# Encoder layer step with two FFNs, gated convolution and latent-compressed attention

A Trainium2 kernel in Tile, and a series of changes to it. Each change is traced through the code, then its result is given.

The kernel keeps the gained activations as split pairs `xh` and `xl` and streams every weight block except `wkv` through `wblock`: a DMA into `raw`, then a ScalarE copy and a VectorE subtraction into `hi` and `lo`. `mm3` forms each product of split pairs with three TensorE matmuls into PSUM. The first FFN accumulates into `y`; the mixing stage expands four heads at a time into `K`, `Vh`, `Vl` and `Q`, runs scores, a max-shifted softmax and values per head (the sample rows' values per group), then a three-tap convolution, and spills both branches to DRAM. The last stage gates and projects the branches, adds the residual and runs the second FFN. Tiles live in pools with a fixed slot count per tag, and the framework derives semaphores from the recorded reads and writes of each tile.

## The inputs

The reference program's inputs, by name, type and shape:

~~~text
x_prompt: float32 [1, 512, 1024]
x_sample: float32 [1, 32, 1024]
cache_conv: float32 [1, 1, 2, 1024]
cache_kv_latent: float32 [1, 1, 256, 128]
cache_k_rope: float32 [1, 1, 256, 32]
meta_tokens: float32 [16, 1024]
ffn1_norm: float32 [1, 1024]
ffn1_w_gate: float32 [1, 1024, 2816]
ffn1_w_up: float32 [1, 1024, 2816]
ffn1_w_down: float32 [1, 2816, 1024]
mix_norm: float32 [1, 1024]
w_in_all: float32 [1, 1024, 5664]
conv_w: float32 [1, 3, 1024]
w_conv_out: float32 [1, 1024, 1024]
q_a_norm: float32 [1, 384]
w_uq: float32 [1, 384, 1536]
kv_a_norm: float32 [1, 128]
w_ukv: float32 [1, 128, 2048]
q_norm: float32 [1, 96]
k_norm: float32 [1, 96]
w_mla_out: float32 [1, 1024, 1024]
w_out_all: float32 [1, 1024, 1024]
ffn2_norm: float32 [1, 1024]
ffn2_w_gate: float32 [1, 1024, 2816]
ffn2_w_up: float32 [1, 1024, 2816]
ffn2_w_down: float32 [1, 2816, 1024]
~~~

## The kernel

This version passes the check below.

~~~python
from contextlib import ExitStack
import numpy as np
import concourse.bacc as bacc
import concourse.bass as bass
import concourse.tile as tile
from concourse import mybir
from concourse._compat import with_exitstack
from concourse.bass_utils import run_bass_kernel_spmd
from concourse.masks import make_identity
F32 = mybir.dt.float32
F32R = mybir.dt.float32r
I32 = mybir.dt.int32
AF = mybir.ActivationFunctionType
ALU = mybir.AluOpType
AX = mybir.AxisListType
PSUM = bass.MemoryType.PSUM
DRAM = bass.MemoryType.DRAM
P = 128
D = 1024
KD = D // P
META, SAMP, SEQ, PAST = 16, 32, 512, 256
MS = META + SAMP
T = MS + SEQ
L = SAMP + SEQ
FF = 2816
NF = FF // P
HEADS, NOPE, ROPE, QK, VD = 16, 64, 32, 96, 64
HALF = ROPE // 2
QLORA, KVL = 384, 128
KQ = QLORA // P
EPS = 1e-6
CHUNK = 64
NQ = SEQ // P
G = 4
NG = HEADS // G
OB, OC, OV = 0, D, 2 * D
OQ = 3 * D
OKV = OQ + QLORA
OGC = OKV + KVL + ROPE
OGM = OGC + D
KEYS = PAST + SAMP + META + SEQ
KP = PAST + SAMP
QP = 96
QW = QP + SAMP + SEQ
NEG = -1e30
WMAX = 1152
@with_exitstack
def encoder_step(ctx: ExitStack, tc: tile.TileContext, i, o, dbg=None):
    nc = tc.nc
    V, S, PE, GP = nc.vector, nc.scalar, nc.tensor, nc.gpsimd
    def dma(out, in_):
        return nc.sync.dma_start(out, in_)
    def f(ap):
        return ap.bitcast(F32)
    gp = ctx.enter_context(tc.tile_pool(name="glob", bufs=1))
    wp = ctx.enter_context(tc.tile_pool(name="wts", bufs=3))
    dp = ctx.enter_context(tc.tile_pool(name="spill", bufs=1, space=DRAM))
    ident = gp.tile([P, P], F32, tag="ident", name="ident")
    make_identity(nc, ident)
    ones = gp.tile([P, 1], F32, tag="ones", name="ones")
    GP.memset(ones, 1.0)
    cT = gp.tile([P, 72], F32, tag="cT", name="cT")
    gkv = gp.tile([P, KVL], F32, tag="gkv", name="gkv")
    cs = gp.tile([P, 5, 2, HALF], F32, tag="cs", name="cs")
    xh = gp.tile([P, KD, T], F32R, tag="xh", name="xh")
    xl = gp.tile([P, KD, T], F32R, tag="xl", name="xl")
    r1 = gp.tile([P, 5], F32, tag="r1", name="r1")
    r2 = gp.tile([P, 5], F32, tag="r2", name="r2")
    r3 = gp.tile([P, 5], F32, tag="r3", name="r3")
    gqk = gp.tile([P, 2], F32, tag="gqk", name="gqk")
    y_dram = dp.tile([KD, P, T], F32, tag="y_dram", name="y_dram")
    cy_dram = dp.tile([KD, P, L], F32, tag="cy_dram", name="cy_dram")
    at_dram = dp.tile([KD, P, L], F32, tag="at_dram", name="at_dram")
    G1, GM, G2, GQA, CW, CC = 0, 8, 16, 24, 27, 51
    def split(hi, lo, src):
        S.copy(hi, src)
        V.tensor_sub(lo, src, f(hi))
    def wblock(srcs):
        raw = wp.tile([P, WMAX], F32, tag="wr", name="wr")
        hi = wp.tile([P, WMAX], F32R, tag="wh", name="wh")
        lo = wp.tile([P, WMAX], F32R, tag="wl", name="wl")
        pos = 0
        views = []
        for src in srcs:
            k, c = src.shape[0] // P, src.shape[1]
            dma(
                raw[:, pos : pos + k * c].rearrange("p (k c) -> p k c", c=c),
                src.rearrange("(k p) c -> p k c", p=P),
            )
            views.append(
                tuple(
                    t[:, pos : pos + k * c].rearrange("p (k c) -> p k c", c=c)
                    for t in (hi, lo)
                )
            )
            pos += k * c
        split(hi[:, :pos], lo[:, :pos], raw[:, :pos])
        return views
    def mm3(out, a, b, start, stop):
        PE.matmul(out, a[0], b[0], start=start, stop=False)
        PE.matmul(out, a[0], b[1], start=False, stop=False)
        PE.matmul(out, a[1], b[0], start=False, stop=stop)
    def rsqrt(pool, out, v, n, tag):
        sh = list(v.shape)
        a = pool.tile(sh, F32, tag=tag + "a", name=tag + "a")
        b = pool.tile(sh, F32, tag=tag + "b", name=tag + "b")
        V.tensor_scalar(
            out.bitcast(I32), v.bitcast(I32), -0.5, 1597463007.0, op0=ALU.mult, op1=ALU.add
        )
        for _ in range(3):
            V.tensor_mul(a, out, out)
            V.scalar_tensor_tensor(b, a, -0.5, v, op0=ALU.mult, op1=ALU.mult)
            V.scalar_tensor_tensor(out, b, 1.5, out, op0=ALU.add, op1=ALU.mult)
    def spread(psum, rstd, R, n_ms, meta_first):
        for t in range(5):
            ps = psum.tile([P, 512], F32, tag="acc", name="spread")
            n = P if t < 4 else n_ms
            PE.matmul(
                ps[:, :n],
                rstd[:n, t : t + 1].to_broadcast([n, P]),
                ident[:n, :n],
                start=True,
                stop=True,
            )
            if t < 4:
                V.tensor_copy(R[:, MS + t * P : MS + (t + 1) * P], ps[:, :P])
            elif meta_first:
                V.tensor_copy(R[:, :MS], ps[:, :MS])
            else:
                V.tensor_copy(R[:, META:MS], ps[:, :SAMP])
                if n_ms > SAMP:
                    V.tensor_copy(R[:, :META], ps[:, SAMP:MS])
    def halves(ap, lo=0):
        n = (T - lo) // 2
        return ap[:, lo:].rearrange("p (h n) -> p h n", n=n)
    def ffn(pool, psum, wg, wu, wd, lo, y, R, chunks, done):
        n = (T - lo) // 2
        Rv = halves(R, lo)
        cols = [slice(lo + j * n, lo + (j + 1) * n) for j in range(2)]
        f0 = 0
        for c, nf in enumerate(chunks):
            ah = pool.tile([P, max(chunks), T], F32R, tag="ah", name="ah")
            al = pool.tile([P, max(chunks), T], F32R, tag="al", name="al")
            for j in range(nf):
                fc = slice((f0 + j) * P, (f0 + j + 1) * P)
                acc = []
                for w in (wg, wu):
                    ((wh, wl),) = wblock([w[:, fc]])
                    ps = psum.tile([P, 2, 512], F32, tag="acc", name="gu")
                    for k in range(KD):
                        for q in range(2):
                            mm3(
                                ps[:, q, :n],
                                (wh[:, k], wl[:, k]),
                                (xh[:, k, cols[q]], xl[:, k, cols[q]]),
                                k == 0,
                                k == KD - 1,
                            )
                    acc.append(ps)
                tg = pool.tile([P, 2, n], F32, tag="tg", name="tg", bufs=2)
                V.tensor_mul(tg, acc[0][:, :, :n], Rv)
                sg = pool.tile([P, 2, n], F32, tag="sg", name="sg", bufs=2)
                S.activation(sg, tg, AF.Silu)
                tu = pool.tile([P, 2, n], F32, tag="tu", name="tu", bufs=2)
                V.tensor_mul(tu, acc[1][:, :, :n], Rv)
                V.tensor_mul(tu, tu, sg)
                S.copy(halves(ah[:, j], lo), tu)
                V.tensor_sub(halves(al[:, j], lo), tu, f(halves(ah[:, j], lo)))
            for m in range(KD):
                ((wh, wl),) = wblock([wd[f0 * P : (f0 + nf) * P, m * P : (m + 1) * P]])
                ps = psum.tile([P, 2, 512], F32, tag="acc", name="dn")
                for j in range(nf):
                    for q in range(2):
                        mm3(
                            ps[:, q, :n],
                            (wh[:, j], wl[:, j]),
                            (ah[:, j, cols[q]], al[:, j, cols[q]]),
                            j == 0,
                            j == nf - 1,
                        )
                V.scalar_tensor_tensor(
                    halves(y[:, m], lo), ps[:, :, :n], 0.5, halves(y[:, m], lo),
                    op0=ALU.mult, op1=ALU.add,
                )
                if c == len(chunks) - 1:
                    done(m)
            f0 += nf
    def gained(m, ysrc, gain, lo, sq, tmp):
        g = cT[:, gain + m : gain + m + 1]
        S.activation(xh[:, m, lo:], ysrc, AF.Identity, scale=g)
        V.scalar_tensor_tensor(
            xl[:, m, lo:], ysrc, g, f(xh[:, m, lo:]), op0=ALU.mult, op1=ALU.subtract
        )
        if m == 0:
            GP.tensor_mul(sq[:, lo:], ysrc, ysrc)
        else:
            GP.tensor_mul(tmp[:, lo:], ysrc, ysrc)
            GP.tensor_add(sq[:, lo:], sq[:, lo:], tmp[:, lo:])
    def norm_stats(pool, psum, sq, rstd, meta):
        ps = psum.tile([P, 2, 512], F32, tag="acc", name="stat")[:, 0]
        ms = pool.tile([P, 5], F32, tag="ms", name="ms")
        V.memset(ms, 1.0)
        for t in range(4):
            PE.matmul(
                ps[:, t : t + 1], sq[:, MS + t * P : MS + (t + 1) * P], ones,
                start=True, stop=True,
            )
        if meta:
            sqm = pool.tile([P, MS], F32, tag="sqm", name="sqm")
            GP.tensor_copy(sqm[:, :SAMP], sq[:, META:MS])
            GP.tensor_copy(sqm[:, SAMP:], sq[:, :META])
            PE.matmul(ps[:MS, 4:5], sqm, ones, start=True, stop=True)
        else:
            PE.matmul(ps[:SAMP, 4:5], sq[:, META:MS], ones, start=True, stop=True)
        V.tensor_scalar(ms[:, :4], ps[:, :4], 1.0 / D, EPS, op0=ALU.mult, op1=ALU.add)
        n = MS if meta else SAMP
        V.tensor_scalar(ms[:n, 4:5], ps[:n, 4:5], 1.0 / D, EPS, op0=ALU.mult, op1=ALU.add)
        rsqrt(pool, rstd, ms, 5, "nr")
    def spread2(psum, rstd, R, n=MS):
        for t in range(5):
            if t % 2 == 0:
                ps = psum.tile([P, 2, 512], F32, tag="acc", name="spread")
            m = P if t < 4 else n
            PE.matmul(
                ps[:, t % 2, :m], rstd[:m, t : t + 1].to_broadcast([m, P]), ident[:m, :m],
                start=True, stop=True,
            )
            if t < 4:
                V.tensor_copy(R[:, MS + t * P : MS + (t + 1) * P], ps[:, t % 2, :P])
            else:
                V.tensor_copy(R[:, META:MS], ps[:, t % 2, :SAMP])
                if n > SAMP:
                    V.tensor_copy(R[:, :META], ps[:, t % 2, SAMP:MS])
    kvt = gp.tile([P, 5, KVL + ROPE], F32, tag="kvt", name="kvt")
    R1 = gp.tile([P, T], F32, tag="R", name="R1", bufs=2)
    with ExitStack() as es:
        pool = es.enter_context(tc.tile_pool(name="ffn1", bufs=1))
        y = pool.tile([P, KD, T], F32, tag="y", name="y")
        R2 = gp.tile([P, T], F32, tag="R", name="R2", bufs=2)
        yms = pool.tile([P, KD, MS], F32, tag="yms", name="yms")
        sq = pool.tile([P, T], F32, tag="sq", name="sq")
        tmp = pool.tile([P, T], F32, tag="sqt", name="sqt")
        with tc.tile_pool(name="ps0", bufs=8, space=PSUM) as psum:
            xp = pool.tile([P, 4, D], F32, tag="ah", name="xp")
            xm = pool.tile([P, D], F32, tag="al", name="xm")
            craw = pool.tile([P, P], F32, tag="craw", name="craw")
            for s, n, r in (
                (i["ffn1_norm"], 8, G1), (i["mix_norm"], 8, GM), (i["ffn2_norm"], 8, G2),
                (i["q_a_norm"], 3, GQA),
            ):
                dma(craw[r : r + n], s.rearrange("o (k p) -> (o k) p", p=P))
            dma(craw[CW : CW + 24], i["conv_w"].rearrange("o j (k p) -> (o j k) p", p=P))
            dma(craw[CC : CC + 16], i["cache_conv"].rearrange("o b j (k p) -> (o b j k) p", p=P))
            dma(xm[:META], i["meta_tokens"])
            dma(xm[META:MS], i["x_sample"][0])
            for t in range(4):
                dma(xp[:, t], i["x_prompt"][0, t * P : (t + 1) * P])
            qkr = pool.tile([2, QK], F32, tag="qkr", name="qkr")
            dma(qkr[0:1], i["q_norm"])
            dma(qkr[1:2], i["k_norm"])
            dma(gkv, i["kv_a_norm"].to_broadcast([P, KVL]))
            dma(cs, i["c_rope"])
            ps = psum.tile([P, 512], F32, tag="acc", name="pc")
            PE.transpose(ps[:, : CC + 16], craw[: CC + 16], ident[: CC + 16, : CC + 16])
            V.tensor_copy(cT[:, : CC + 16], ps[:, : CC + 16])
            ps = psum.tile([P, 512], F32, tag="acc", name="pc")
            PE.transpose(ps[:QK, :2], qkr, ident[:2, :2])
            V.tensor_copy(gqk[:QK], ps[:QK, :2])
            ss = pool.tile([P, 5], F32, tag="ss", name="ss")
            V.memset(ss, 1.0)
            for q in range(2):
                c0, c1 = ((0, 304), (304, 560))[q]
                for k in range(KD):
                    ps = psum.tile([P, 512], F32, tag="acc", name="px")
                    kc = slice(k * P, (k + 1) * P)
                    if q == 0:
                        PE.transpose(ps[:, :MS], xm[:MS, kc], ident[:MS, :MS])
                    for j in range(2):
                        t = 2 * q + j
                        off = MS + t * P - c0
                        PE.transpose(ps[:, off : off + P], xp[:, t, kc], ident)
                    src = ps[:, : c1 - c0]
                    g = cT[:, G1 + k : G1 + k + 1]
                    S.activation(xh[:, k, c0:c1], src, AF.Identity, scale=g)
                    V.scalar_tensor_tensor(
                        xl[:, k, c0:c1], src, g, f(xh[:, k, c0:c1]),
                        op0=ALU.mult, op1=ALU.subtract,
                    )
                    V.tensor_copy(y[:, k, c0:c1], src)
            for t in range(5):
                junk = pool.tile([P, D], F32, tag="junk", name="junk")
                src = xp[:, t] if t < 4 else xm[:MS]
                n = P if t < 4 else MS
                S.activation(junk[:n], src, AF.Square, accum_out=ss[:n, t : t + 1])
            ms = pool.tile([P, 5], F32, tag="ms", name="ms")
            V.tensor_scalar(ms, ss, 1.0 / D, EPS, op0=ALU.mult, op1=ALU.add)
            rsqrt(pool, r1, ms, 5, "nr")
            spread(psum, r1, R1, MS, True)
        with tc.tile_pool(name="ps1", bufs=4, space=PSUM) as psum:
            def done(m):
                dma(y_dram[m], y[:, m])
                V.tensor_copy(yms[:, m, :SAMP], y[:, m, META:MS])
                V.tensor_copy(yms[:, m, SAMP:], y[:, m, :META])
                gained(m, y[:, m], GM, 0, sq, tmp)
            ffn(
                pool, psum, i["ffn1_w_gate"][0], i["ffn1_w_up"][0], i["ffn1_w_down"][0],
                0, y, R1, (8, 8, 6), done,
            )
            norm_stats(pool, psum, sq, r2, True)
            wkv = pool.tile([P, KD, KVL + ROPE], F32, tag="wkv", name="wkv")
            dma(wkv, i["w_in_all"][0, :, OKV:OGC].rearrange("(k p) c -> p k c", p=P))
            for k in range(KD):
                V.tensor_scalar_mul(wkv[:, k], wkv[:, k], cT[:, GM + k : GM + k + 1])
            V.memset(kvt[:, 4], 0.0)
            for t in range(5):
                if t % 2 == 0:
                    ps = psum.tile([P, 2, 512], F32, tag="acc", name="kv")
                n = P if t < 4 else MS
                out = ps[:n, t % 2, : KVL + ROPE]
                for k in range(KD):
                    lhs = y[:, k, MS + t * P : MS + (t + 1) * P] if t < 4 else yms[:, k]
                    PE.matmul(out, lhs, wkv[:, k], start=k == 0, stop=k == KD - 1)
                S.copy(kvt[:n, t], out)
            spread2(psum, r2, R2)
    with ExitStack() as es:
        pool = es.enter_context(tc.tile_pool(name="mix", bufs=1))
        psum = es.enter_context(tc.tile_pool(name="ps2", bufs=3, space=PSUM))
        def acc():
            return psum.tile([P, 512], F32, tag="acc", name="acc")
        def tps():
            return psum.tile([P, 512], F32, tag="t", name="t")
        RR = pool.tile([P, T], F32, tag="RR", name="RR")
        GP.tensor_mul(RR, R2, R2)
        sqw = pool.tile([P, 7 * G * NOPE], F32, tag="sqw", name="sqw", bufs=1)
        kpe = pool.tile([P, 7, ROPE], F32, tag="kpe", name="kpe")
        pc = pool.tile([P, 2, KVL], F32, tag="pc", name="pc")
        dma(pc, i["cache_kv_latent"][0, 0].rearrange("(t p) c -> p t c", p=P))
        dma(kpe[:, 5:7], i["cache_k_rope"][0, 0].rearrange("(t p) c -> p t c", p=P))
        V.tensor_mul(kvt, kvt, r2[:, :, None].to_broadcast([P, 5, KVL + ROPE]))
        kv = kvt[:, :, :KVL]
        sqk = sqw[:, : 5 * KVL].rearrange("p (t c) -> p t c", c=KVL)
        V.tensor_mul(sqk, kv, kv)
        sk = pool.tile([P, 5], F32, tag="sk", name="sk")
        rk5 = pool.tile([P, 5], F32, tag="rk5", name="rk5")
        V.reduce_sum(sk, sqk, axis=AX.X)
        V.tensor_scalar(sk, sk, 1.0 / KVL, EPS, op0=ALU.mult, op1=ALU.add)
        rsqrt(pool, rk5, sk, 5, "kr")
        V.tensor_mul(kv, kv, rk5[:, :, None].to_broadcast([P, 5, KVL]))
        V.tensor_mul(kv, kv, gkv[:, None, :].to_broadcast([P, 5, KVL]))
        dma(o[3][0, 0, META:].rearrange("(t p) c -> p t c", p=P), kvt[:, :4, :KVL])
        dma(o[3][0, 0, :META], kvt[SAMP:MS, 4, :KVL])
        dma(o[6][0, 0], kvt[:SAMP, 4, :KVL])
        def rope(x1, x2, cos, sin, y1, y2, shape):
            n = int(np.prod(shape[1:]))
            tmp = []
            for j, (a, b) in enumerate(((x1, cos), (x2, sin), (x2, cos), (x1, sin))):
                t = pool.tile([P, 5 * G * HALF], F32, tag=f"rt{j}", name="rt")
                t = t[:, :n]
                if len(shape) == 4:
                    t = t.rearrange("p (a b c) -> p a b c", b=shape[2], c=shape[3])
                else:
                    t = t.rearrange("p (a c) -> p a c", c=shape[2])
                GP.tensor_mul(t, a, b)
                tmp.append(t)
            GP.tensor_sub(y1, tmp[0], tmp[1])
            GP.tensor_add(y2, tmp[2], tmp[3])
        rope(
            kvt[:, :, KVL : KVL + HALF], kvt[:, :, KVL + HALF :], cs[:, :, 0], cs[:, :, 1],
            kpe[:, :5, :HALF], kpe[:, :5, HALF:], [P, 5, HALF],
        )
        dma(o[4][0, 0, META:].rearrange("(t p) c -> p t c", p=P), kpe[:, :4])
        dma(o[4][0, 0, :META], kpe[SAMP:MS, 4])
        dma(o[7][0, 0], kpe[:SAMP, 4])
        ssr = pool.tile([P, 7], F32, tag="ssr", name="ssr")
        sqr = pool.tile([P, 7, ROPE], F32, tag="sqr", name="sqr")
        V.tensor_mul(sqr, kpe, kpe)
        V.reduce_sum(ssr, sqr, axis=AX.X)
        kvh = pool.tile([P, 7 * P], F32R, tag="kvh", name="kvh")
        kvl = pool.tile([P, 7 * P], F32R, tag="kvl", name="kvl")
        V.memset(f(kvh[:, 512:640]), 0.0)
        V.memset(f(kvl[:, 512:640]), 0.0)
        ps = tps()
        for t in range(4):
            PE.transpose(ps[:, t * P : (t + 1) * P], kvt[:, t, :KVL], ident)
        split(kvh[:, :512], kvl[:, :512], ps)
        ps = tps()
        PE.transpose(ps[:, :MS], kvt[:MS, 4, :KVL], ident[:MS, :MS])
        for t in range(2):
            PE.transpose(ps[:, P + t * P : P + (t + 1) * P], pc[:, t], ident)
        split(kvh[:, 512 : 512 + MS], kvl[:, 512 : 512 + MS], ps[:, :MS])
        split(kvh[:, 640:896], kvl[:, 640:896], ps[:, P : 3 * P])
        qh = pool.tile([P, KQ, L], F32R, tag="qh", name="qh")
        ql = pool.tile([P, KQ, L], F32R, tag="ql", name="ql")
        sqq = pool.tile([P, L], F32, tag="sqq", name="sqq")
        NL = L // 2
        for m in range(KQ):
            ((wh, wl),) = wblock([i["w_in_all"][0, :, OQ + m * P : OQ + (m + 1) * P]])
            g = cT[:, GQA + m : GQA + m + 1]
            for q in range(2):
                ps = acc()[:, :NL]
                c = slice(q * NL, (q + 1) * NL)
                x = slice(META + q * NL, META + (q + 1) * NL)
                for k in range(KD):
                    mm3(ps, (wh[:, k], wl[:, k]), (xh[:, k, x], xl[:, k, x]), k == 0, k == KD - 1)
                S.activation(qh[:, m, c], ps, AF.Identity, scale=g)
                V.scalar_tensor_tensor(
                    ql[:, m, c], ps, g, f(qh[:, m, c]), op0=ALU.mult, op1=ALU.subtract
                )
                if m == 0:
                    S.activation(sqq[:, c], ps, AF.Square)
                else:
                    S.activation(sqw[:, c], ps, AF.Square)
                    GP.tensor_add(sqq[:, c], sqq[:, c], sqw[:, c])
        ps = tps()
        for t in range(4):
            PE.matmul(
                ps[:, t : t + 1], sqq[:, SAMP + t * P : SAMP + (t + 1) * P], ones,
                start=True, stop=True,
            )
        PE.matmul(ps[:SAMP, 4:5], sqq[:, :SAMP], ones, start=True, stop=True)
        mq = pool.tile([P, 5], F32, tag="mq", name="mq")
        rq = pool.tile([P, 5], F32, tag="rq", name="rq")
        rq2 = pool.tile([P, 5], F32, tag="rq2", name="rq2")
        V.memset(mq, 1.0)
        V.scalar_tensor_tensor(
            mq[:, :4], ps[:, :4], 1.0 / QLORA, r2[:, :4], op0=ALU.mult, op1=ALU.mult
        )
        V.scalar_tensor_tensor(
            mq[:SAMP, 4:5], ps[:SAMP, 4:5], 1.0 / QLORA, r2[:SAMP, 4:5],
            op0=ALU.mult, op1=ALU.mult,
        )
        V.tensor_mul(mq, mq, r2)
        V.tensor_scalar_add(mq, mq, EPS)
        rsqrt(pool, rq, mq, 5, "kr")
        V.tensor_mul(rq, rq, r2)
        V.tensor_mul(rq2, rq, rq)
        gs = pool.tile([P, 1], F32, tag="gs", name="gs")
        V.scalar_tensor_tensor(
            gs[:QK], gqk[:QK, 0:1], QK ** -0.5, gqk[:QK, 1:2], op0=ALU.mult, op1=ALU.mult
        )
        KR = QK + 4
        kTh = pool.tile([P, KEYS], F32R, tag="kTh", name="kTh")
        kTl = pool.tile([P, KEYS], F32R, tag="kTl", name="kTl")
        qTh = pool.tile([P, QW], F32R, tag="qTh", name="qTh")
        qTl = pool.tile([P, QW], F32R, tag="qTl", name="qTl")
        cm = sqw[QK:KR, : KEYS + QW]
        dma(cm, i["c_mask"])
        S.copy(kTh[QK:KR], cm[:, :KEYS])
        S.copy(qTh[QK:KR], cm[:, KEYS:])
        V.memset(f(kTl[QK:KR]), 0.0)
        V.memset(f(qTl[QK:KR]), 0.0)
        V.memset(f(qTh[:QK, :QP]), 0.0)
        V.memset(f(qTl[:QK, :QP]), 0.0)
        NV = [META + (t + 1) * P for t in range(NQ)]
        PO = [sum(NV[:t]) + 32 * t for t in range(NQ)]
        pw = pool.tile([P, sum(NV) + 32 * NQ], F32, tag="pw", name="pw")
        for t in range(NQ):
            GP.memset(pw[:, PO[t] : PO[t] + 32], 0.0)
        NT = [512, 384, 256, 256]
        pTh = [pool.tile([P, n], F32R, tag=f"pTh{j}", name="pTh") for j, n in enumerate(NT)]
        pTl = [pool.tile([P, n], F32R, tag=f"pTl{j}", name="pTl") for j, n in enumerate(NT)]
        V.memset(f(pTh[3][:, :P]), 0.0)
        V.memset(f(pTl[3][:, :P]), 0.0)
        pMh = pool.tile([P, 512], F32R, tag="pMh", name="pMh")
        pMl = pool.tile([P, 512], F32R, tag="pMl", name="pMl")
        def expand(g):
            ((u0h, u0l),) = wblock([i["w_uq"][0, : 2 * P, g * G * QK : (g + 1) * G * QK]])
            (u1h, u1l), (kwh, kwl) = wblock(
                [
                    i["w_uq"][0, 2 * P :, g * G * QK : (g + 1) * G * QK],
                    i["w_ukv"][0, :, g * G * P : (g + 1) * G * P],
                ]
            )
            K = pool.tile([P, 7, G, QK], F32, tag="K", name="K")
            Vh = pool.tile([P, 7, G, VD], F32R, tag="Vh", name="Vh")
            Vl = pool.tile([P, 7, G, VD], F32R, tag="Vl", name="Vl")
            for t in range(7):
                ps = acc()
                c = slice(t * P, (t + 1) * P)
                mm3(ps, (kvh[:, c], kvl[:, c]), (kwh[:, 0], kwl[:, 0]), True, True)
                ps = ps.rearrange("p (h c) -> p h c", c=P)
                S.copy(K[:, t, :, :NOPE], ps[:, :, :NOPE])
                split(Vh[:, t], Vl[:, t], ps[:, :, NOPE:])
            sq = sqw.rearrange("p (t h c) -> p t h c", h=G, c=NOPE)
            GP.tensor_mul(sq, K[:, :, :, :NOPE], K[:, :, :, :NOPE])
            vk = pool.tile([P, 7, G], F32, tag="vk", name="vk")
            rk = pool.tile([P, 7, G], F32, tag="rk", name="rk")
            V.reduce_sum(vk, sq, axis=AX.X)
            V.tensor_add(vk, vk, ssr[:, :, None].to_broadcast([P, 7, G]))
            V.tensor_scalar(vk, vk, 1.0 / QK, EPS, op0=ALU.mult, op1=ALU.add)
            rsqrt(pool, rk, vk, 7 * G, "ka")
            V.tensor_mul(
                K[:, :, :, :NOPE], K[:, :, :, :NOPE],
                rk[:, :, :, None].to_broadcast([P, 7, G, NOPE]),
            )
            V.tensor_mul(
                K[:, :, :, NOPE:], kpe[:, :, None, :].to_broadcast([P, 7, G, ROPE]),
                rk[:, :, :, None].to_broadcast([P, 7, G, ROPE]),
            )
            Q = pool.tile([P, 5, G, QK], F32, tag="Q", name="Q")
            for t in range(5):
                ps = acc()[:, : G * QK]
                c = slice(SAMP + t * P, SAMP + (t + 1) * P) if t < 4 else slice(0, P)
                for k in range(KQ):
                    w = (u0h[:, k], u0l[:, k]) if k < 2 else (u1h[:, 0], u1l[:, 0])
                    mm3(ps, (qh[:, k, c], ql[:, k, c]), w, k == 0, k == KQ - 1)
                S.copy(Q[:, t], ps.rearrange("p (h c) -> p h c", c=QK))
            sqv = pool.tile([P, 5 * G * QK], F32, tag="sqv", name="sqv")
            sq = sqv.rearrange("p (t h c) -> p t h c", h=G, c=QK)
            GP.tensor_mul(sqv, Q.rearrange("p t h c -> p (t h c)"), Q.rearrange("p t h c -> p (t h c)"))
            vq = pool.tile([P, 5, G], F32, tag="vq", name="vq")
            rr = pool.tile([P, 5, G], F32, tag="rr", name="rr")
            V.reduce_sum(vq, sq, axis=AX.X)
            V.scalar_tensor_tensor(
                vq, vq, 1.0 / QK, rq2[:, :, None].to_broadcast([P, 5, G]),
                op0=ALU.mult, op1=ALU.mult,
            )
            V.tensor_scalar_add(vq, vq, EPS)
            rsqrt(pool, rr, vq, 5 * G, "qa")
            V.tensor_mul(rr, rr, rq[:, :, None].to_broadcast([P, 5, G]))
            V.tensor_mul(Q, Q, rr[:, :, :, None].to_broadcast([P, 5, G, QK]))
            rope(
                Q[:, :, :, NOPE : NOPE + HALF], Q[:, :, :, NOPE + HALF :],
                cs[:, :, 0, None, :].to_broadcast([P, 5, G, HALF]),
                cs[:, :, 1, None, :].to_broadcast([P, 5, G, HALF]),
                Q[:, :, :, NOPE : NOPE + HALF], Q[:, :, :, NOPE + HALF :], [P, 5, G, HALF],
            )
            return K, Vh, Vl, Q
        def head(h, K, Vh, Vl, Q, at, pS):
            pk = acc()
            for t in range(4):
                PE.transpose(pk[:QK, t * P : (t + 1) * P], K[:, t, h], ident)
            ck = slice(KP + META, KEYS)
            S.activation(kTh[:QK, ck], pk[:QK], AF.Identity, scale=gs[:QK])
            V.scalar_tensor_tensor(
                kTl[:QK, ck], pk[:QK], gs[:QK], f(kTh[:QK, ck]), op0=ALU.mult, op1=ALU.subtract
            )
            pk = acc()
            for t in range(2):
                PE.transpose(pk[:QK, t * P : (t + 1) * P], K[:, 5 + t, h], ident)
            PE.transpose(pk[:QK, PAST : PAST + MS], K[:MS, 4, h], ident[:MS, :MS])
            e = PAST + MS
            PE.transpose(pk[:QK, e : e + SAMP], Q[:SAMP, 4, h], ident[:SAMP, :SAMP])
            S.activation(kTh[:QK, :e], pk[:QK, :e], AF.Identity, scale=gs[:QK])
            V.scalar_tensor_tensor(
                kTl[:QK, :e], pk[:QK, :e], gs[:QK], f(kTh[:QK, :e]),
                op0=ALU.mult, op1=ALU.subtract,
            )
            cq = slice(QP, QP + SAMP)
            split(qTh[:QK, cq], qTl[:QK, cq], pk[:QK, e : e + SAMP])
            pk = acc()
            for t in range(4):
                PE.transpose(pk[:QK, t * P : (t + 1) * P], Q[:, t, h], ident)
            cq = slice(QP + SAMP, QW)
            split(qTh[:QK, cq], qTl[:QK, cq], pk[:QK])
            nm = pool.tile([P, 5], F32, tag="nm", name="nm", bufs=2)
            sm = pool.tile([P, 5], F32, tag="sm", name="sm", bufs=2)
            inv = pool.tile([P, 5], F32, tag="inv", name="inv", bufs=2)
            def score(out, q0, k0, n):
                mm3(
                    out,
                    (qTh[:KR, q0 : q0 + P], qTl[:KR, q0 : q0 + P]),
                    (kTh[:KR, k0 : k0 + n], kTl[:KR, k0 : k0 + n]),
                    True,
                    True,
                )
            def soft(col, src, dst, rows=slice(0, P)):
                V.tensor_reduce(
                    nm[rows, col : col + 1], src, axis=AX.XY if len(src.shape) == 3 else AX.X,
                    op=ALU.max, negate=True,
                )
                S.activation(
                    dst, src, AF.Exp, bias=nm[rows, col : col + 1], accum_out=sm[rows, col : col + 1]
                )
            ps = psum.tile([P, 2, 512], F32, tag="s", name="s", bufs=1)
            q0 = QP + SAMP
            score(ps[:, 0, :192], q0, KP, 192)
            score(ps[:, 0, 192 : 192 + NV[1]], q0 + P, KP, NV[1])
            score(ps[:, 1, : NV[2]], q0 + 2 * P, KP, NV[2])
            def pv(t):
                return pw[:, PO[t] + 32 : PO[t] + 32 + NV[t]]
            soft(0, ps[:, 0, : NV[0]], pv(0))
            soft(1, ps[:, 0, 192 : 192 + NV[1]], pv(1))
            soft(2, ps[:, 1, : NV[2]], pv(2))
            ps = psum.tile([P, 2, 512], F32, tag="s", name="s", bufs=1)
            n = NV[3] // 2
            for j in range(2):
                score(ps[:, j, :n], q0 + 3 * P, KP + j * n, n)
            soft(3, ps[:, :, :n], pv(3).rearrange("p (j n) -> p j n", n=n))
            V.reciprocal(inv[:, :4], sm[:, :4])
            for t in range(NQ):
                V.tensor_scalar_mul(pv(t), pv(t), inv[:, t : t + 1])
            rows = slice(SAMP * h, SAMP * (h + 1))
            ps = tps()
            score(ps[:, :KP], QP - SAMP * h, 0, KP)
            soft(4, ps[rows, :KP], pS[rows], rows)
            V.reciprocal(inv[rows, 4:5], sm[rows, 4:5])
            V.tensor_scalar_mul(pS[rows], pS[rows], inv[rows, 4:5])
            ps = tps()
            for t in range(NQ):
                PE.transpose(ps[:MS, t * P : (t + 1) * P], pw[:, PO[t] : PO[t] + MS], ident)
            split(pMh[:MS], pMl[:MS], ps[:MS])
            for j in range(NQ):
                ps = tps()
                for t in range(j, NQ):
                    a = PO[t] + MS + j * P
                    PE.transpose(ps[:, (t - j) * P : (t - j + 1) * P], pw[:, a : a + P], ident)
                n = (NQ - j) * P
                z = NT[j] - n
                split(pTh[j][:, z:], pTl[j][:, z:], ps[:, :n])
            ov = tps()
            c = slice((h // 2) * 2, (h // 2) * 2 + 2)
            def vv(t, rows=slice(0, P)):
                return tuple(
                    v[rows, t, c].rearrange("p h c -> p (h c)") for v in (Vh, Vl)
                )
            mr = slice(SAMP, MS)
            for j in range(NQ):
                mm3(ov[:, 512 - NT[j] :], vv(j), (pTh[j], pTl[j]), j == 0, False)
            mm3(ov, vv(4, mr), (pMh[mr], pMl[mr]), False, True)
            half = slice((h % 2) * VD, (h % 2 + 1) * VD)
            V.tensor_copy(at[half, h // 2, SAMP:], ov[half])
        def sample_values(Vh, Vl, at, pS):
            ps = tps()
            for j in range(2):
                PE.transpose(ps[:, j * P : (j + 1) * P], pS[:, j * P : (j + 1) * P], ident)
            PE.transpose(ps[:SAMP, 2 * P : 3 * P], pS[:, 2 * P :], ident)
            sh = pool.tile([P, 3, P], F32R, tag="sTh", name="sTh")
            sl = pool.tile([P, 3, P], F32R, tag="sTl", name="sTl")
            split(sh[:, :2], sl[:, :2], ps[:, : 2 * P].rearrange("p (j c) -> p j c", c=P))
            split(sh[:SAMP, 2], sl[:SAMP, 2], ps[:SAMP, 2 * P : 3 * P])
            ov = tps()
            for j, (t, n) in enumerate(((5, P), (6, P), (4, SAMP))):
                mm3(
                    ov[:, : G * VD],
                    (sh[:n, j], sl[:n, j]),
                    tuple(v[:n, t].rearrange("p h c -> p (h c)") for v in (Vh, Vl)),
                    j == 0,
                    j == 2,
                )
            so = pool.tile([P, G * VD], F32, tag="so", name="so")
            S.copy(so, ov[:, : G * VD])
            ps = tps()
            for j in range(2):
                PE.transpose(ps[:, j * P : (j + 1) * P], so[:, j * P : (j + 1) * P], ident)
            for h in range(G):
                half = slice((h % 2) * VD, (h % 2 + 1) * VD)
                a = (h // 2) * P + h * SAMP
                V.tensor_copy(at[half, h // 2, :SAMP], ps[half, a : a + SAMP])
        for g in range(NG):
            K, Vh, Vl, Q = expand(g)
            at = pool.tile([P, G // 2, L], F32, tag="at", name="at")
            pS = pool.tile([P, KP], F32, tag="pS", name="pS")
            for h in range(G):
                head(h, K, Vh, Vl, Q, at, pS)
            sample_values(Vh, Vl, at, pS)
            for j in range(G // 2):
                dma(at_dram[g * (G // 2) + j], at[:, j])
        ncv = pool.tile([P, 4, KD], F32, tag="ncv", name="ncv")
        NC = (T - META + 4) // 2
        C0 = META - 4
        EX = SEQ + 2 + SAMP + 2
        for c in range(KD):
            def project(off, lo, n):
                ((wh, wl),) = wblock([i["w_in_all"][0, :, off + c * P : off + (c + 1) * P]])
                for q in range(2):
                    ps = acc()[:, :n]
                    x = slice(lo + q * n, lo + (q + 1) * n)
                    for k in range(KD):
                        mm3(ps, (wh[:, k], wl[:, k]), (xh[:, k, x], xl[:, k, x]), k == 0, k == KD - 1)
                    yield q, ps, x
            c1 = pool.tile([P, 2 * NC], F32, tag="c1", name="c1")
            for q, ps, x in project(OC, C0, NC):
                V.tensor_mul(c1[:, q * NC : (q + 1) * NC], ps, RR[:, x])
            ext = pool.tile([P, EX], F32, tag="ext", name="ext")
            GP.tensor_copy(
                ext[:, SEQ + 2 : SEQ + 4],
                cT[:, CC : CC + 16].rearrange("p (j k) -> p j k", k=KD)[:, :, c],
            )
            for q, ps, x in project(OV, C0, NC):
                b = q * NC
                if q == 0:
                    V.tensor_mul(ext[:, :2], ps[:, 2:4], c1[:, 2:4])
                    V.tensor_mul(ext[:, SEQ + 4 :], ps[:, 4 : 4 + SAMP], c1[:, 4 : 4 + SAMP])
                    V.tensor_mul(
                        ext[:, 2 : 2 + NC - 36], ps[:, 36:], c1[:, 36:NC]
                    )
                else:
                    V.tensor_mul(ext[:, 2 + NC - 36 : 2 + SEQ], ps, c1[:, NC:])
            GP.tensor_copy(ncv[:, 0:2, c], ext[:, SEQ : SEQ + 2])
            GP.tensor_copy(ncv[:, 2:4, c], ext[:, EX - 2 : EX])
            cv = pool.tile([P, EX - 2], F32, tag="cv", name="cv")
            taps = [cT[:, CW + 8 * j + c : CW + 8 * j + c + 1] for j in range(3)]
            S.activation(cv, ext[:, : EX - 2], AF.Identity, scale=taps[0])
            for j in (1, 2):
                V.scalar_tensor_tensor(
                    cv, ext[:, j : j + EX - 2], taps[j], cv, op0=ALU.mult, op1=ALU.add
                )
            b1 = pool.tile([P, L], F32, tag="b1", name="b1")
            for q, ps, x in project(OB, META, NL):
                V.tensor_mul(b1[:, q * NL : (q + 1) * NL], ps, R2[:, x])
            GP.tensor_mul(b1[:, :SAMP], b1[:, :SAMP], cv[:, SEQ + 2 :])
            GP.tensor_mul(b1[:, SAMP:], b1[:, SAMP:], cv[:, :SEQ])
            dma(cy_dram[c], b1)
        ps = tps()
        PE.transpose(ps[: 4 * KD, :P], ncv.rearrange("p j c -> p (j c)"), ident)
        nco = pool.tile([4 * KD, P], F32, tag="nco", name="nco")
        V.tensor_copy(nco, ps[: 4 * KD, :P])
        for j in range(2):
            dma(o[2][0, 0, j].rearrange("(c p) -> c p", p=P), nco[j * KD : (j + 1) * KD])
            dma(o[5][0, 0, j].rearrange("(c p) -> c p", p=P), nco[(2 + j) * KD : (3 + j) * KD])
    with ExitStack() as es:
        yp = es.enter_context(tc.tile_pool(name="y2", bufs=1))
        y = yp.tile([P, KD, T], F32, tag="y", name="y")
        R3 = gp.tile([P, T], F32, tag="R", name="R3", bufs=2)
        NL = L // 2
        with ExitStack() as es2:
            pool = es2.enter_context(tc.tile_pool(name="late", bufs=1))
            psum = es2.enter_context(tc.tile_pool(name="ps3", bufs=4, space=PSUM))
            sq = pool.tile([P, T], F32, tag="sq", name="sq")
            tmp = pool.tile([P, T], F32, tag="sqt", name="sqt")
            def reload(src):
                hi = pool.tile([P, KD, L], F32R, tag="vh", name="vh")
                lo = pool.tile([P, KD, L], F32R, tag="vl", name="vl")
                for k in range(KD):
                    raw = pool.tile([P, L], F32, tag="raw", name="raw", bufs=3)
                    dma(raw, src[k])
                    split(hi[:, k], lo[:, k], raw)
                return hi, lo
            def project(w, ops, off):
                ((wh, wl),) = wblock([w])
                ps = psum.tile([P, 2, 512], F32, tag="acc", name="late")
                for k in range(KD):
                    for q in range(2):
                        x = slice(off + q * NL, off + (q + 1) * NL)
                        mm3(
                            ps[:, q, :NL], (wh[:, k], wl[:, k]),
                            (ops[0][:, k, x], ops[1][:, k, x]), k == 0, k == KD - 1,
                        )
                return ps[:, :, :NL]
            def gate(off, m):
                ps = project(i["w_in_all"][0, :, off + m * P : off + (m + 1) * P], (xh, xl), META)
                sg = pool.tile([P, 2, NL], F32, tag="sg", name="sg", bufs=3)
                V.tensor_mul(sg, ps, halves(R2, META))
                S.activation(sg, sg, AF.Sigmoid)
                return sg
            cb = pool.tile([P, KD, L], F32, tag="cb", name="cb")
            ops = reload(cy_dram)
            for m in range(KD):
                sg = gate(OGC, m)
                ps = project(i["w_conv_out"][0, :, m * P : (m + 1) * P], ops, 0)
                V.tensor_mul(cb[:, m].rearrange("p (h n) -> p h n", n=NL), ps, sg)
            ops = reload(at_dram)
            mh = pool.tile([P, KD, L], F32R, tag="mh", name="mh")
            ml = pool.tile([P, KD, L], F32R, tag="ml", name="ml")
            for m in range(KD):
                sg = gate(OGM, m)
                ps = project(i["w_mla_out"][0, :, m * P : (m + 1) * P], ops, 0)
                V.tensor_mul(sg, ps, sg)
                sgf = sg.rearrange("p h n -> p (h n)")
                GP.tensor_add(sgf, sgf, cb[:, m])
                split(mh[:, m], ml[:, m], sgf)
            for m in range(KD):
                ps = project(i["w_out_all"][0, :, m * P : (m + 1) * P], (mh, ml), 0)
                yo = pool.tile([P, L], F32, tag="yo", name="yo", bufs=2)
                dma(yo, y_dram[m, :, META:])
                V.tensor_add(
                    halves(y[:, m], META), ps, yo.rearrange("p (h n) -> p h n", n=NL)
                )
                gained(m, y[:, m, META:], G2, META, sq, tmp)
            norm_stats(pool, psum, sq, r3, False)
            spread2(psum, r3, R3, SAMP)
        with ExitStack() as es2:
            pool = es2.enter_context(tc.tile_pool(name="ffn2", bufs=1))
            psum = es2.enter_context(tc.tile_pool(name="ps4", bufs=4, space=PSUM))
            def done(m):
                ps = psum.tile([P, 2, 512], F32, tag="acc", name="yt")
                for t in range(4):
                    PE.transpose(
                        ps[:, 0, t * P : (t + 1) * P], y[:, m, MS + t * P : MS + (t + 1) * P], ident
                    )
                PE.transpose(ps[:SAMP, 1, :P], y[:, m, META:MS], ident)
                ot = pool.tile([P, 4, P], F32, tag="ot", name="ot", bufs=2)
                os = pool.tile([SAMP, P], F32, tag="os", name="os", bufs=2)
                S.copy(ot, ps[:, 0].rearrange("p (t c) -> p t c", c=P))
                V.tensor_copy(os, ps[:SAMP, 1, :P])
                mc = slice(m * P, (m + 1) * P)
                dma(o[0][0, :, mc].rearrange("(t p) c -> p t c", p=P), ot)
                dma(o[1][0, :, mc], os)
            ffn(
                pool, psum, i["ffn2_w_gate"][0], i["ffn2_w_up"][0], i["ffn2_w_down"][0],
                META, y, R3, (8, 8, 6), done,
            )
_OUTS = [
    (1, SEQ, D), (1, SAMP, D), (1, 1, 2, D), (1, 1, META + SEQ, KVL), (1, 1, META + SEQ, ROPE),
    (1, 1, 2, D), (1, 1, SAMP, KVL), (1, 1, SAMP, ROPE),
]
def constants():
    inv = (10000.0 ** (-np.arange(HALF, dtype=np.float64) / HALF)).astype(np.float32)
    pos = np.zeros((P, 5), np.float32)
    for t in range(4):
        pos[:, t] = META + t * P + np.arange(P)
    pos[:SAMP, 4] = META + PAST + np.arange(SAMP)
    pos[SAMP:MS, 4] = np.arange(META)
    ang = (pos[:, :, None] * inv).astype(np.float64)
    c_rope = np.stack([np.cos(ang), np.sin(ang)], axis=2).astype(np.float32)
    mask = np.zeros((4, KEYS + QW), np.float32)
    for t in range(NQ):
        k0 = KP + META + t * P + CHUNK
        mask[t, k0 : k0 + CHUNK] = NEG
        q0 = KEYS + QP + SAMP + t * P
        mask[t, q0 : q0 + CHUNK] = 1.0
    return {"c_rope": c_rope, "c_mask": mask}
def build(inputs, debug=False):
    nc = bacc.Bacc("TRN2", target_bir_lowering=False, num_devices=1, dynamic_dma_scratch_size=1024)
    arrays, ins = {}, {}
    for name, a in list(inputs.items()) + list(constants().items()):
        a = np.ascontiguousarray(a)
        arrays[f"in_{name}_dram"] = a
        ap = nc.dram_tensor(
            f"in_{name}_dram", a.shape, mybir.dt.from_np(a.dtype), kind="ExternalInput"
        ).ap()
        ins[name] = ap
    outs = [
        nc.dram_tensor(f"out_{n}_dram", s, F32, kind="ExternalOutput").ap()
        for n, s in enumerate(_OUTS)
    ]
    dbg = None
    if debug:
        dbg = nc.dram_tensor("dbg", (KD, P, T), F32, kind="ExternalOutput").ap()
    with tile.TileContext(nc) as tc:
        encoder_step(tc, ins, outs, dbg)
    return nc, arrays
def kernel(**inputs):
    nc, arrays = build(inputs)
    r = run_bass_kernel_spmd(nc, [arrays], core_ids=[0])
    return tuple(r.results[0][f"out_{n}_dram"] for n in range(len(_OUTS)))
~~~

## The check

Each version is built for the chip and then run in the instruction-level simulator with its race detector on. The run must end, and the outputs must be finite and agree with the reference within bounds. A version can fail by a data race (a PSUM bank conflict among them), a semaphore race, a deadlock, NaN or inf, wrong values, a read of memory that it has not written, or a refusal by the build. The simulator fills memory that was never written with NaN and refuses most reads of bytes that still belong to an earlier tile. Tile gives a tile its slot at its first write; tiles of one tag take their slots in the order in which the code first writes them, while other ready work may be reordered; a deadlock over slots is found when the kernel is built.

## Change 1, to the kernel above

~~~diff
--- before.py
+++ after.py
@@ -43,7 +43,7 @@
 QP = 96
 QW = QP + SAMP + SEQ
 NEG = -1e30
-WMAX = 1152
+WMAX = 1024
 @with_exitstack
 def encoder_step(ctx: ExitStack, tc: tile.TileContext, i, o, dbg=None):
     nc = tc.nc
@@ -75,10 +75,11 @@
     def split(hi, lo, src):
         S.copy(hi, src)
         V.tensor_sub(lo, src, f(hi))
-    def wblock(srcs):
-        raw = wp.tile([P, WMAX], F32, tag="wr", name="wr")
-        hi = wp.tile([P, WMAX], F32R, tag="wh", name="wh")
-        lo = wp.tile([P, WMAX], F32R, tag="wl", name="wl")
+    def wblock(srcs, pool=None, n=WMAX, bufs=3):
+        pool = pool or wp
+        raw = pool.tile([P, n], F32, tag="wr", name="wr", bufs=bufs)
+        hi = pool.tile([P, n], F32R, tag="wh", name="wh", bufs=bufs)
+        lo = pool.tile([P, n], F32R, tag="wl", name="wl", bufs=bufs)
         pos = 0
         views = []
         for src in srcs:
@@ -326,9 +327,11 @@
         pool = es.enter_context(tc.tile_pool(name="mix", bufs=1))
         psum = es.enter_context(tc.tile_pool(name="ps2", bufs=3, space=PSUM))
         def acc():
-            return psum.tile([P, 512], F32, tag="acc", name="acc")
+            return psum.tile([P, 512], F32, tag="acc", name="acc", bufs=2)
+        def facc():
+            return psum.tile([P, 512], F32, tag="f", name="f", bufs=2)
         def tps():
-            return psum.tile([P, 512], F32, tag="t", name="t")
+            return psum.tile([P, 512], F32, tag="t", name="t", bufs=2)
         RR = pool.tile([P, T], F32, tag="RR", name="RR")
         GP.tensor_mul(RR, R2, R2)
         sqw = pool.tile([P, 7 * G * NOPE], F32, tag="sqw", name="sqw", bufs=1)
@@ -464,7 +467,9 @@
         pMh = pool.tile([P, 512], F32R, tag="pMh", name="pMh")
         pMl = pool.tile([P, 512], F32R, tag="pMl", name="pMl")
         def expand(g):
-            ((u0h, u0l),) = wblock([i["w_uq"][0, : 2 * P, g * G * QK : (g + 1) * G * QK]])
+            ((u0h, u0l),) = wblock(
+                [i["w_uq"][0, : 2 * P, g * G * QK : (g + 1) * G * QK]], pool, 896, 1
+            )
             (u1h, u1l), (kwh, kwl) = wblock(
                 [
                     i["w_uq"][0, 2 * P :, g * G * QK : (g + 1) * G * QK],
@@ -664,7 +669,7 @@
             def project(off, lo, n):
                 ((wh, wl),) = wblock([i["w_in_all"][0, :, off + c * P : off + (c + 1) * P]])
                 for q in range(2):
-                    ps = acc()[:, :n]
+                    ps = facc()[:, :n]
                     x = slice(lo + q * n, lo + (q + 1) * n)
                     for k in range(KD):
                         mm3(ps, (wh[:, k], wl[:, k]), (xh[:, k, x], xl[:, k, x]), k == 0, k == KD - 1)
~~~

The change narrows `WMAX` to 1024, lets `wblock` take a pool, width and buffer count, stages the first `w_uq` block in single 896-column slots of the `mix` pool, and gives the conv `project` its own PSUM tag `f`. Two things are to be checked: whether the `mix` and `wts` tiles together fit SBUF, and whether tags `acc`, `f`, `t` and `s` fit PSUM's eight banks.

`glob` takes 45,632 bytes per partition: `xh` and `xl` 17,920 each, two `R` slots of 2,240, `kvt` 3,200, the rest small. `wts` has nine tiles of now 4,096 bytes, 36,864. `mix` gains three slots of 3,584 and comes to 144,256; among its largest are `Vh` with `Vl` (14,336), `qh` with `ql` (13,056) and `pTh` with `pTl` (11,264). The sum is 226,752. SBUF offers 224 KiB less the 1 KiB of `dynamic_dma_scratch_size=1024`, about 228,352, so all fit. The blocks fit too: `project` needs 8 × 128 = 1,024 columns, the first `w_uq` block 768, the second call 384 + 512 = 896.

An `acc`, `f` or `t` tile is 512 F32, one 2 KiB bank, and each tag has two slots: six banks. `s` is `[P, 2, 512]` with `bufs=1`: two more, eight in all.

Two slots per tag suffice. Each `acc`, `f` or `t` tile is filled from SBUF and read out without needing a later tile of its tag; the `ov` matmuls read SBUF tiles that earlier `split` calls filled. The single `wh` and `wl` slots of `mix` pass to the next group's first block after this group's last `k < 2` `Q` matmuls, which need no block of a later group.

Verdict: it passes the check.

Result: the version passed the check.

## Change 2, on top of change 1

~~~diff
--- before.py
+++ after.py
@@ -43,7 +43,7 @@
 QP = 96
 QW = QP + SAMP + SEQ
 NEG = -1e30
-WMAX = 1024
+WMAX = 1152
 @with_exitstack
 def encoder_step(ctx: ExitStack, tc: tile.TileContext, i, o, dbg=None):
     nc = tc.nc
~~~

The change sets `WMAX` back to 1152, widening the three-buffered `wr`, `wh` and `wl` tiles of the `wts` pool while the `mix` pool keeps its own 896-column set. Two things are to be checked: whether `glob`, `wts` and `mix` together fit a partition of SBUF, and whether the `ffn1`, `late` and `ffn2` pools still fit beside the wider `wts` tiles.

`glob` holds 45,632 bytes per partition: `xh` and `xl` 17,920 each, two `R` slots 4,480, `kvt` 3,200, the remaining constants and statistics 2,112. `wts` holds three tags times three slots of 1,152 F32, 9 × 4,608 = 41,472. `mix` keeps every tag of the version it starts from: its own `wr`, `wh` and `wl` at 896 × 4 = 3,584 each, `K` 10,752, `Vh` and `Vl` 14,336, `qh` and `ql` 13,056, `pTh` and `pTl` 11,264, `Q` and `sqv` 15,360, and the smaller tiles, 144,256 in all.

The three are open together and add up to 231,360 bytes. The Trainium skill, page "SBUF — State Buffer", gives 224 KiB per partition, which is 229,376 even before the descriptor scratch is taken off. `mix` exceeds what is left.

The other pools are smaller. Beside the 87,104 bytes of `glob` and `wts`, `ffn1` needs 83,648, `y2` with `late` 126,944, and `y2` with `ffn2` 71,936. Each of those fits; allocation stops at `tc.tile_pool(name="mix", bufs=1)`.

Verdict: the build refuses it.

Result: the version was refused by the build.

~~~text
ValueError: Not enough space for pool "mix" with 140.875 kb per partition, max_allocated=0 in MemoryType.SB. There was 137.78125 kb per partition left
  Pool allocated at kernel.py:327
  line 840, in kernel: nc, arrays = build(inputs)
  line 837, in build: encoder_step(tc, ins, outs, dbg)
~~~

## Change 3, on top of change 1

~~~diff
--- before.py
+++ after.py
@@ -43,7 +43,8 @@
 QP = 96
 QW = QP + SAMP + SEQ
 NEG = -1e30
-WMAX = 1024
+WMAX = KD * P
+WE = G * (KQ * QK + P)
 @with_exitstack
 def encoder_step(ctx: ExitStack, tc: tile.TileContext, i, o, dbg=None):
     nc = tc.nc
@@ -474,7 +475,8 @@
                 [
                     i["w_uq"][0, 2 * P :, g * G * QK : (g + 1) * G * QK],
                     i["w_ukv"][0, :, g * G * P : (g + 1) * G * P],
-                ]
+                ],
+                pool, 896, 1,
             )
             K = pool.tile([P, 7, G, QK], F32, tag="K", name="K")
             Vh = pool.tile([P, 7, G, VD], F32R, tag="Vh", name="Vh")
~~~

The change writes `WMAX` as `KD * P`, adds a constant `WE`, and moves the second `wblock` call of `expand` into the `mix` pool with width 896 and one buffer. Two things are to be checked: whether the second call's `wr`, `wh` and `wl` can get slots while `u0h` and `u0l` await the `Q` matmuls, and whether both calls' blocks fit 896 columns.

Both calls now draw `wr`, `wh` and `wl` from `mix` with `bufs=1`. The first call's `raw` is done with after `split`, so the second call's DMAs obtain the single `wr` slot. The second call's `S.copy(hi, src)` needs the single `wh` slot. `u0h` holds it until its last read, `w = (u0h[:, k], u0l[:, k]) if k < 2`, in the `Q` loop over five `t`.

Those `Q` matmuls write `acc` tiles that come after seven `acc` tiles of the `K` loop. Tiles of one tag are first written in code order, and the first of the seven is written by `mm3` reading `kwh[:, 0]`, a view of the second call's `hi`. The circle closes: that `hi` waits for `u0h`, `u0h` for the `Q` matmuls, these for the `K` tiles, and those for that `hi`. One slot faces two tiles that must live together. The second `raw` stays unsplit, so the next group's first DMA gets no `wr` slot.

The widths are fine: 2 × 384 = 768 and 384 + 512 = 896. `WMAX` is still 8 × 128 = 1,024.

Verdict: it deadlocks.

Result: the version deadlocked.

~~~text
DeadlockException: Deadlock detected!
Tile wr_5265 (needed by I-5268, InstDMACopy from kernel.py::53) is waiting for a slot of tag 'wr' (without tag= or offset=, a tile's tag is its name) of pool 'mix' (bufs=1); all of that tag's slots are held by wr_4626.
Tile wh_4627 (needed by I-4631, InstTensorCopy from kernel.py::77) is waiting for a slot of tag 'wh' (without tag= or offset=, a tile's tag is its name) of pool 'mix' (bufs=1); all of that tag's slots are held by wh_4621.
Tile wh_8944 (needed by I-8947, InstTensorCopy from kernel.py::77) is waiting for a slot of tag 'wh' (without tag= or offset=, a tile's tag is its name) of pool 'wts' (bufs=3); all of that tag's slots are held by wh_8772, wh_8830, wh_8886.
[cut]
~~~

## Change 4, on top of change 1

~~~diff
--- before.py
+++ after.py
@@ -43,7 +43,8 @@
 QP = 96
 QW = QP + SAMP + SEQ
 NEG = -1e30
-WMAX = 1024
+WMAX = KD * P
+WE = G * (KQ * QK + P)
 @with_exitstack
 def encoder_step(ctx: ExitStack, tc: tile.TileContext, i, o, dbg=None):
     nc = tc.nc
@@ -75,11 +76,10 @@
     def split(hi, lo, src):
         S.copy(hi, src)
         V.tensor_sub(lo, src, f(hi))
-    def wblock(srcs, pool=None, n=WMAX, bufs=3):
-        pool = pool or wp
-        raw = pool.tile([P, n], F32, tag="wr", name="wr", bufs=bufs)
-        hi = pool.tile([P, n], F32R, tag="wh", name="wh", bufs=bufs)
-        lo = pool.tile([P, n], F32R, tag="wl", name="wl", bufs=bufs)
+    def wblock(srcs, tiles=None):
+        raw, hi, lo = tiles or (
+            wp.tile([P, WMAX], d, tag=t, name=t) for d, t in ((F32, "wr"), (F32R, "wh"), (F32R, "wl"))
+        )
         pos = 0
         views = []
         for src in srcs:
@@ -334,7 +334,7 @@
             return psum.tile([P, 512], F32, tag="t", name="t", bufs=2)
         RR = pool.tile([P, T], F32, tag="RR", name="RR")
         GP.tensor_mul(RR, R2, R2)
-        sqw = pool.tile([P, 7 * G * NOPE], F32, tag="sqw", name="sqw", bufs=1)
+        sqw = pool.tile([P, 5 * G * QK], F32, tag="sqw", name="sqw")
         kpe = pool.tile([P, 7, ROPE], F32, tag="kpe", name="kpe")
         pc = pool.tile([P, 2, KVL], F32, tag="pc", name="pc")
         dma(pc, i["cache_kv_latent"][0, 0].rearrange("(t p) c -> p t c", p=P))
@@ -467,14 +467,14 @@
         pMh = pool.tile([P, 512], F32R, tag="pMh", name="pMh")
         pMl = pool.tile([P, 512], F32R, tag="pMl", name="pMl")
         def expand(g):
-            ((u0h, u0l),) = wblock(
-                [i["w_uq"][0, : 2 * P, g * G * QK : (g + 1) * G * QK]], pool, 896, 1
-            )
-            (u1h, u1l), (kwh, kwl) = wblock(
-                [
-                    i["w_uq"][0, 2 * P :, g * G * QK : (g + 1) * G * QK],
-                    i["w_ukv"][0, :, g * G * P : (g + 1) * G * P],
-                ]
+            wu = i["w_uq"][0, :, g * G * QK : (g + 1) * G * QK]
+            (uh, ul), (kwh, kwl) = wblock(
+                [wu, i["w_ukv"][0, :, g * G * P : (g + 1) * G * P]],
+                (
+                    sqw,
+                    pool.tile([P, WE], F32R, tag="weh", name="weh"),
+                    pool.tile([P, WE], F32R, tag="wel", name="wel"),
+                ),
             )
             K = pool.tile([P, 7, G, QK], F32, tag="K", name="K")
             Vh = pool.tile([P, 7, G, VD], F32R, tag="Vh", name="Vh")
@@ -486,7 +486,7 @@
                 ps = ps.rearrange("p (h c) -> p h c", c=P)
                 S.copy(K[:, t, :, :NOPE], ps[:, :, :NOPE])
                 split(Vh[:, t], Vl[:, t], ps[:, :, NOPE:])
-            sq = sqw.rearrange("p (t h c) -> p t h c", h=G, c=NOPE)
+            sq = sqw[:, : 7 * G * NOPE].rearrange("p (t h c) -> p t h c", h=G, c=NOPE)
             GP.tensor_mul(sq, K[:, :, :, :NOPE], K[:, :, :, :NOPE])
             vk = pool.tile([P, 7, G], F32, tag="vk", name="vk")
             rk = pool.tile([P, 7, G], F32, tag="rk", name="rk")
@@ -507,12 +507,13 @@
                 ps = acc()[:, : G * QK]
                 c = slice(SAMP + t * P, SAMP + (t + 1) * P) if t < 4 else slice(0, P)
                 for k in range(KQ):
-                    w = (u0h[:, k], u0l[:, k]) if k < 2 else (u1h[:, 0], u1l[:, 0])
-                    mm3(ps, (qh[:, k, c], ql[:, k, c]), w, k == 0, k == KQ - 1)
+                    mm3(
+                        ps, (qh[:, k, c], ql[:, k, c]), (uh[:, k], ul[:, k]), k == 0, k == KQ - 1
+                    )
                 S.copy(Q[:, t], ps.rearrange("p (h c) -> p h c", c=QK))
-            sqv = pool.tile([P, 5 * G * QK], F32, tag="sqv", name="sqv")
-            sq = sqv.rearrange("p (t h c) -> p t h c", h=G, c=QK)
-            GP.tensor_mul(sqv, Q.rearrange("p t h c -> p (t h c)"), Q.rearrange("p t h c -> p (t h c)"))
+            sq = sqw.rearrange("p (t h c) -> p t h c", h=G, c=QK)
+            Qf = Q.rearrange("p t h c -> p (t h c)")
+            GP.tensor_mul(sqw, Qf, Qf)
             vq = pool.tile([P, 5, G], F32, tag="vq", name="vq")
             rr = pool.tile([P, 5, G], F32, tag="rr", name="rr")
             V.reduce_sum(vq, sq, axis=AX.X)
~~~

The change merges the two `wblock` calls of `expand` into one, staged raw in `sqw` and split into `weh` and `wel`, and reuses a wider `sqw` in place of `sqv`. Two things are to be checked: whether every reader of `sqw` finishes before its next overwrite, across groups too, and whether `sqw`, `weh` and `wel` hold each view laid over them.

`sqw` is one tile, and the framework tracks read-after-write and write-after-read on it. The `c_mask` rows are read by two `S.copy` calls before the first weight DMA lands there. Within a group the order is: the two DMAs write `raw`; `split` reads it on ScalarE and VectorE; `GP.tensor_mul(sq, K[:, :, :, :NOPE], K[:, :, :, :NOPE])` overwrites it; `V.reduce_sum(vk, sq, axis=AX.X)` reads; `GP.tensor_mul(sqw, Qf, Qf)` overwrites; `V.reduce_sum(vq, sq, axis=AX.X)` reads. The next group's DMAs wait for that last read. `weh` and `wel` have one slot each, freed by the group's final `Q` matmul. That matmul needs only its own group's blocks, so waits run one way from group to group.

`sqw` has 5 × 4 × 96 = 1,920 columns. The weights need 3 × 384 + 512 = 1,664, the mask 816 + 640 = 1,456, the `K` squares 7 × 4 × 64 = 1,792, the `Q` squares exactly 1,920. `WE` is 4 × (288 + 128) = 1,664, so `uh` takes columns 0 to 1,151 as three blocks of 384 and `kwh` the remaining 512.

Verdict: it passes the check.

Result: the version passed the check.

## Change 5, on top of change 1

~~~diff
--- before.py
+++ after.py
@@ -474,7 +474,8 @@
                 [
                     i["w_uq"][0, 2 * P :, g * G * QK : (g + 1) * G * QK],
                     i["w_ukv"][0, :, g * G * P : (g + 1) * G * P],
-                ]
+                ],
+                pool, 896, 1,
             )
             K = pool.tile([P, 7, G, QK], F32, tag="K", name="K")
             Vh = pool.tile([P, 7, G, VD], F32R, tag="Vh", name="Vh")
@@ -486,7 +487,7 @@
                 ps = ps.rearrange("p (h c) -> p h c", c=P)
                 S.copy(K[:, t, :, :NOPE], ps[:, :, :NOPE])
                 split(Vh[:, t], Vl[:, t], ps[:, :, NOPE:])
-            sq = sqw.rearrange("p (t h c) -> p t h c", h=G, c=NOPE)
+            sq = sqw[:, : 7 * G * NOPE].rearrange("p (t h c) -> p t h c", h=G, c=NOPE)
             GP.tensor_mul(sq, K[:, :, :, :NOPE], K[:, :, :, :NOPE])
             vk = pool.tile([P, 7, G], F32, tag="vk", name="vk")
             rk = pool.tile([P, 7, G], F32, tag="rk", name="rk")
~~~

The change passes `pool, 896, 1` to the second `wblock` call of `expand` as well, and slices `sqw` explicitly to `7 * G * NOPE` columns before its rearrange. Two things are to be checked: whether the two calls can share one slot each of `wr`, `wh` and `wl` given when `u0h` and `u0l` are last read, and whether the sliced `sqw` covers exactly the `K` squares.

In `expand` the first call puts `u0h` and `u0l` into the only `wh` and `wl` slots of `mix`; the second call asks for the same tags with the same `bufs=1`. The `wr` slot passes on once the first `split` has read it, and the second DMAs fill it. `hi` for `u1h` and `kwh` then needs the `wh` slot. The last readers of `u0h` are the `k < 2` matmuls of `Q` tile `t = 4`.

To reach them, seven `acc` tiles of the `K` loop must first be written, since a tag's tiles are first written in code order, and `mm3` fills those from `kwh` and `kwl`. A `Q` tile's sum also closes only at `k = 2` with `u1h[:, 0]`. So `u0h` waits for matmuls that wait for the second `hi`, and the second `hi` waits for `u0h`: two live tiles, one slot. The second `raw` is never split, and the next group's `wr` request stalls behind it.

`sqw` is 7 × 4 × 64 = 1,792 columns wide, so the slice `sqw[:, : 7 * G * NOPE]` is the whole tile and matches the `K` squares.

Verdict: it deadlocks.

Result: the version deadlocked.

~~~text
DeadlockException: Deadlock detected!
Tile wr_5265 (needed by I-5268, InstDMACopy from kernel.py::52) is waiting for a slot of tag 'wr' (without tag= or offset=, a tile's tag is its name) of pool 'mix' (bufs=1); all of that tag's slots are held by wr_4626.
Tile wh_4627 (needed by I-4631, InstTensorCopy from kernel.py::76) is waiting for a slot of tag 'wh' (without tag= or offset=, a tile's tag is its name) of pool 'mix' (bufs=1); all of that tag's slots are held by wh_4621.
Tile wh_8944 (needed by I-8947, InstTensorCopy from kernel.py::76) is waiting for a slot of tag 'wh' (without tag= or offset=, a tile's tag is its name) of pool 'wts' (bufs=3); all of that tag's slots are held by wh_8772, wh_8830, wh_8886.
[cut]
~~~

## Change 6, on top of change 1

~~~diff
--- before.py
+++ after.py
@@ -43,7 +43,7 @@
 QP = 96
 QW = QP + SAMP + SEQ
 NEG = -1e30
-WMAX = 1024
+WMAX = 1152
 @with_exitstack
 def encoder_step(ctx: ExitStack, tc: tile.TileContext, i, o, dbg=None):
     nc = tc.nc
@@ -467,9 +467,7 @@
         pMh = pool.tile([P, 512], F32R, tag="pMh", name="pMh")
         pMl = pool.tile([P, 512], F32R, tag="pMl", name="pMl")
         def expand(g):
-            ((u0h, u0l),) = wblock(
-                [i["w_uq"][0, : 2 * P, g * G * QK : (g + 1) * G * QK]], pool, 896, 1
-            )
+            ((u0h, u0l),) = wblock([i["w_uq"][0, : 2 * P, g * G * QK : (g + 1) * G * QK]])
             (u1h, u1l), (kwh, kwl) = wblock(
                 [
                     i["w_uq"][0, 2 * P :, g * G * QK : (g + 1) * G * QK],
@@ -669,7 +667,7 @@
             def project(off, lo, n):
                 ((wh, wl),) = wblock([i["w_in_all"][0, :, off + c * P : off + (c + 1) * P]])
                 for q in range(2):
-                    ps = facc()[:, :n]
+                    ps = acc()[:, :n]
                     x = slice(lo + q * n, lo + (q + 1) * n)
                     for k in range(KD):
                         mm3(ps, (wh[:, k], wl[:, k]), (xh[:, k, x], xl[:, k, x]), k == 0, k == KD - 1)
~~~

The change restores `WMAX` to 1152, returns the first `w_uq` block to the three-buffered `wts` pool, and has the conv `project` take its PSUM tile from `acc` instead of `facc`. Two things are to be checked: whether two `acc` slots suffice for `expand`, `head` and `project` without a circular wait, and whether the wider `wts` tiles fit SBUF beside the `mix` pool.

Each `acc` tile is consumed without needing a later one. In the `K` loop `mm3` fills it and `S.copy` and `split` empty it; in the `Q` loop nine matmuls fill it and one `S.copy` empties it. In `head` each `pk` goes to `kTh`, `kTl`, `qTh` or `qTl` before the next. `project` yields one tile at a time, and the caller's `V.tensor_mul` calls read it with SBUF operands. Two slots therefore always turn over. In `wts`, a group holds the `u0h` block and the `kwh` block, two of three slots; the next group's first block can take the third, and a group needs no block of its successor. `acc` and `t` take two banks each and `s` two; eight hold even counting two for `f`.

`wts` is 9 × 4,608 = 41,472 bytes and `glob` 45,632. `mix` no longer holds three slots of 3,584, so its tags come to 133,504. The sum is 220,608, under 224 KiB less 1 KiB of scratch, 228,352. The 768-, 896- and 1,024-column blocks all fit in 1,152.

Verdict: it passes the check.

Result: the version passed the check.
